# A change to a kernel

A Trainium2 kernel in raw Bass. Each change is traced through the code before it is run; then its result is given, and at the end why.

## The inputs

From the reference program:

~~~python
D_MODEL = 2048
BATCH = 1
SEQ = 256
DEPTH = 1
SGU_WIDTH = D_MODEL // 2
SGU_CHUNK = 128
SGU_GROUPS = 8
SGU_GROUP_DIM = SGU_WIDTH // SGU_GROUPS
HY_WIDTH = D_MODEL // 2
HY_ORDER = 2
HY_SHORT = 3
HY_EMB = 33
HY_BANDS = (HY_EMB - 1) // 2
HY_FILTER_HIDDEN = 64
HY_DIRS = 2
HY_DECAY_TARGET = 1e-2
HY_FAST_DECAY = 0.3
HY_SLOW_DECAY = 1.5
HY_FILTER_INIT_SCALE = 0.05
N_BRANCHES = 2
D_FF = 4 * D_MODEL
IN_WIDTH = 2 * SGU_WIDTH + (HY_ORDER + 1) * HY_WIDTH + N_BRANCHES * D_MODEL
N_MOD = 6
DEEPNORM_ALPHA = (2.0 * DEPTH) ** 0.25
DEEPNORM_BETA = (8.0 * DEPTH) ** -0.25
LN_EPS = 1e-5
DEPTH_2 = 2
PLE_DIM = 256
POOL_EXPAND = 2
E_POOL = POOL_EXPAND * D_MODEL
POOL_WINDOWS = (2, 4, 8, 16)
N_POOL_GROUPS = len(POOL_WINDOWS)
G_POOL = E_POOL // N_POOL_GROUPS
N_HEADS = D_MODEL // 128
Q_RANK = 512
KV_RANK = 512
NOPE_DIM = 128
ROPE_DIM = 64
V_DIM = 128
QK_DIM = NOPE_DIM + ROPE_DIM
E_MLA = N_HEADS * V_DIM
ROPE_THETA = 10000.0
Q_BLOCK = 128
NEG_INF = -1e30
def setup_inputs(seed=0):
    out = dict(first_inputs(seed))
    for name, value in second_inputs(seed + 1).items():
        if name != "x":
            out[name + "_2"] = value
    return out
def setup_inputs(seed=0):
    import zlib
    import numpy as np
    out = dict(_drawn_inputs(seed))
    spreads = {}
    factors = {'b_ada': 4.589,
     'b_in': 8.0,
     'sgu_ln_g': 8.0,
     'sgu_ln_b': 8.0,
     'sgu_b': 8.0,
     'hy_conv_b': 8.0,
     'hy_w1': 5.372,
     'hy_b1': 8.0,
     'hy_w2': 4.528,
     'hy_b2': 8.0,
     'hy_freq': 8.0,
     'hy_w3': 4.513,
     'b_o': 4.278,
     'b_m1': 8.0,
     'b_m2': 3.976,
     'post_norm_2': 2.74,
     'pool_scale_2': 3.306,
     'mla_q_norm_2': 5.577,
     'mla_kv_norm_2': 3.804,
     'ple_norm_2': 23.172}
    for name, (base, spread) in spreads.items():
        noise = np.random.default_rng([zlib.crc32(name.encode()), seed]).standard_normal(out[name].shape)
        drawn = base * np.exp(spread * noise) if base else spread * noise
        out[name] = __import__('jax').numpy.asarray(drawn.astype(out[name].dtype))
    for name, factor in factors.items():
        out[name] = (out[name] * factor).astype(out[name].dtype)
    return out
~~~

## The kernel

This version passes the check below. Parts that the changes do not touch are left out, as marked.

~~~python
from contextlib import ExitStack
import math
import numpy as np
import concourse.bass as bass
from concourse import mybir
from concourse.alu_op_type import AluOpType as ALU
F32 = mybir.dt.float32
F32R = mybir.dt.float32r
I32 = mybir.dt.int32
ACT = mybir.ActivationFunctionType
AX = mybir.AxisListType
ds = bass.ds
P = 128
S = 256
D = 2048
KT = D // P
W1 = D // 2
FF = 4 * D
CH = 512
UNIT = 2048
HALF = UNIT // 2
SLOTS = 4
# ... lines 23 to 26 left out
NOPE, ROPE, VD = 128, 64, 128
# ... lines 28 to 30 left out
HID = 64
# ... lines 32 to 43 left out
    dft = np.stack([cos_tf, -sin_tf, (cos_tf / S).T, (-sin_tf / S).T])
# ... lines 45 to 53 left out
        for to in range(S):
# ... lines 55 to 57 left out
    freq = (10000.0 ** (-np.arange(0, ROPE, 2, dtype=np.float32) / ROPE))[None, :]
# ... lines 59 to 76 left out
        self.first, self.rounds, self.chunks = first, rounds, chunks
# ... lines 78 to 82 left out
    def _line(self, of, i, at_least=False):
# ... lines 84 to 101 left out
    def half(self, i, j):
        return self._line(lambda r: 2 * self.kinds[:self.first + r * self.length + j].count("w"), i)
    def half_slot(self, j, half):
        return (2 * self.kinds[:self.first + j].count("w") + half) % SLOTS
# ... lines 106 to 108 left out
    for name, rounds, chunks in STREAM:
# ... lines 110 to 122 left out
def block_kernel(nc, a, out):
    ctx = ExitStack()
    ST = stages()
    def sem(name):
        return ctx.enter_context(nc.semaphore(name))
    ctx.enter_context(nc.sbuf_tensor("slab", [P, 207 * KB // 4], F32))
    def at(name, kb, shape, dt=F32):
        return nc.alloc_sbuf_tensor_at(name, [P, *shape], dt, offset=16512 + int(kb * KB))
    raw = [at(f"raw{i}", 8 * i, [UNIT]) for i in range(SLOTS)]
    w_hi = [at(f"w_hi{i}", 32 + 4 * i, [HALF], F32R) for i in range(SLOTS)]
    w_lo = [at(f"w_lo{i}", 48 + 4 * i, [HALF], F32R) for i in range(SLOTS)]
# ... lines 134 to 141 stand in the diff
    window = at("window", 140, [2, W1])
    w3 = at("w3", 148, [4 * W1])
# ... lines 144 to 151 left out
    spec_out = [at("spec_out0", 180, [4, CH]), at("spec_out1", 190, [4, CH])]
# ... lines 153 to 173 stand in the diff
    ln_b = at("ln_b", 160, [D])
# ... lines 175 to 212 left out
    y_fm = [at(f"y_fm{i}", 190 + 4 * i, [4, S]) for i in range(2)]
# ... lines 214 to 223 stand in the diff
    ones = at("ones", 204.125, [2])
# ... lines 225 to 233 left out
    freq = at("freq", 189, [ROPE // 2])
# ... lines 235 to 239 left out
    sm_max = at("sm_max", 206.75, [4, 2])
# ... lines 241 to 251 stand in the diff
    lo_split = sem("lo_split")
    first_done = sem("first_done")
    half_used = sem("half_used")
# ... lines 255 to 258 left out
    mod_ready = sem("mod_ready")
    pair_empty = sem("pair_empty")
    wide_empty = sem("wide_empty")
    fm_full = sem("fm_full")
    fm_empty = sem("fm_empty")
    fm_hi = sem("fm_hi")
    fm_lo = sem("fm_lo")
# ... lines 266 to 284 left out
    spec_copied = sem("spec_copied")
    spec_stored = [sem(f"spec_stored{i}") for i in range(2)]
    bias_full = [sem(f"bias_full{i}") for i in range(2)]
# ... lines 288 to 293 left out
    std_ready = sem("std_ready")
# ... lines 295 to 311 stand in the diff
    hy_gated = sem("hy_gated")
    gate_sig = sem("gate_sig")
    gate_stored = [sem(f"gate_stored{i}") for i in range(2)]
    gate_loaded = [sem(f"gate_loaded{i}") for i in range(2)]
    mix_ready = sem("mix_ready")
# ... lines 317 to 359 left out
    o_ready = sem("o_ready")
# ... lines 361 to 367 stand in the diff
    IN_COLS = ([W1, W1 + CH, 0, CH] + [2 * W1 + W1 * part_n + CH * b for b in range(2) for part_n in range(3)] +
               [5 * W1 + CH * n for n in range(8)])
    def chunk_end(st, i, c):
        pattern = "".join(f + r for f, r in st.chunks[:c + 1])
        return st.half(i, pattern.rindex("w")) + 2
# ... lines 373 to 387 left out
    def _(sync):
        def load(st, i, j, src):
            slot = st.slot(j)
            kind = st.pattern[j]
# ... lines 392 to 399 left out
            dst = raw[slot][:, 0:size]
            if len(src.shape) == 3:
                dst = dst.rearrange("p (k n) -> p k n", k=src.shape[1])
            sync.dma_start(dst, src).then_inc(raw_full[slot], 16)
        def by_chunk(w, q, col, kts=4, width=CH):
# ... lines 405 to 408 left out
        def ada(n, block_n):
# ... lines 410 to 418 stand in the diff
        for i in range(8):
# ... lines 420 to 422 left out
        chunk = 0
        kk = 0
        for name in ("in_vu", "in_h", "in_h2", "in_g"):
            st = ST[name]
            for i in range(st.rounds):
                w = 0
                for j, kind in enumerate(st.pattern):
                    if kind == "a":
                        load(st, i, j, ada(kk % 16, 2 + kk // 16))
# ... lines 432 to 438 stand in the diff
        st = ST["mix"]
        w = b = 0
        for j, kind in enumerate(st.pattern):
# ... lines 442 to 448 left out
        def rows(st, w):
            rounds(sync, st, lambda i: [load(st, i, j, by_row(w, i * st.length + j)) for j in range(st.length)])
        st = ST["w_o"]
# ... lines 452 to 486 left out
        st = ST["pool_g"]
# ... lines 488 to 502 left out
        st = ST["mla_in"]
# ... lines 504 to 520 left out
    def _(pool):
        steps = [0]
        def then(ins):
            steps[0] += 1
            ins.then_inc(g_step, 1)
            pool.wait_ge(g_step, steps[0])
# ... lines 527 to 531 left out
        def start_acc(b):
            buf = acc[ADA_ACC[b]]
            nc.gpsimd.memset(buf[:], 0.0).then_inc(acc_zeroed, 1)
            pool.wait_ge(acc_zeroed, b + 1)
            col = ADA_COLS[b] * D
            pool.dma_start(buf[0:1, :], a["b_ada"][:, col:col + D]).then_inc(acc_ready[ADA_ACC[b]], 16)
# ... lines 538 to 540 left out
        for it in range(4):
# ... lines 542 to 545 left out
            nc.gpsimd.tensor_tensor(h_bwd[:], h_fwd[:], h_bwd[:], ALU.subtract).then_inc(filt_sum, 1)
        pool.wait_ge(spec_mm, 4)
        pool.dma_start(sgu_g[:], a["sgu_ln_g"][0].partition_broadcast(P)).then_inc(sgu_consts, 16)
# ... lines 549 to 626 stand in the diff
            for g in range(2):
# ... lines 628 to 633 stand in the diff
        pool.wait_ge(fm_full, 12)
        pool.wait_ge(mix_ready, 4)
        pool.dma_start(ln_g[:], a["ln1_g"][0].partition_broadcast(P)).then_inc(ln_consts, 16)
        pool.dma_start(ln_b[:], a["ln1_b"][0].partition_broadcast(P)).then_inc(ln_consts, 16)
        def pre_add(bias, gate, ready):
            then(nc.gpsimd.tensor_tensor(bias[:], bias[:], gate[:], ALU.mult))
            for t in range(2):
                then(nc.gpsimd.tensor_scalar(res[:, t], res[:, t], ALPHA, 1.0, ALU.mult, ALU.mult))
                nc.gpsimd.tensor_tensor(res[:, t], res[:, t], bias[:], ALU.add).then_inc(pre_ready, 1)
        pool.wait_ge(mod_ready, 4)
# ... lines 644 to 677 left out
        pool.wait_ge(fm_full, 67)
        pool.dma_start(post_g1[:], a["post_norm_2"][1].partition_broadcast(P)).then_inc(post_in[1], 16)
    @block.tensor
    def _(pe):
        mm = nc.tensor.matmul
        def products(st, i, j, half, kt, hi, lo, banks, first, last, tiles=(0, 1)):
            slot = st.half_slot(j, half)
            pe.wait_ge(lo_split, st.half(i, j) + half + 1)
            for c in range(2):
                wh, wl = (w[slot][:, c * CH:(c + 1) * CH] for w in (w_hi, w_lo))
                k = kt + c if isinstance(kt, int) else kt[0]
# ... lines 689 to 695 stand in the diff
            if 1 in tiles:
                ins.then_inc(half_used, 1)
            elif last and half == 1:
                ins.then_inc(first_done, 1)
        def pair(m):
# ... lines 701 to 707 stand in the diff
            kt = 0
            for kind in "".join(st.chunks[c]):
# ... lines 710 to 715 stand in the diff
            slot = g % 2 if slot is None else slot
            if not isinstance(g, int) or g >= 2:
                pe.wait_ge(fm_empty, g - 1)
            for k in range(4):
                for t in range(2):
                    ins = nc.tensor.transpose(fm_ps[slot][:, k, t * P:(t + 1) * P],
                                              src[:, t, (4 * q + k) * P:(4 * q + k + 1) * P], ident[:])
            ins.then_inc(fm_full, 1)
        def wide_products(st, s, hi, lo, kts, jit=False, kt0=0):
            def body(i):
                j = 0
                for c, kinds in enumerate(st.chunks):
# ... lines 728 to 734 left out
                    for q, tiles in ([(q, (0, 1)) for q in range(whole)] +
                                     [(q, (t,)) for t in range(2) for q in range(whole, len(loads))]):
                        kt = 4 * (c % 2) + q if jit else kt0 + 4 * n + q
# ... lines 738 to 747 left out
        def turn_heads(g, q):
# ... lines 749 to 753 left out
            ins.then_inc(fm_full, 1)
        def ada_sum(b, bank):
            pe.wait_ge(ada_added, 16 * (b + 1))
            for k in range(KT):
                ins = mm(ps[:, bank, k:k + 1], acc[ADA_ACC[b]][:, k * P:(k + 1) * P], ones[:, 0:1],
                         start=True, stop=True)
            ins.then_inc(ada_summed, 1)
# ... lines 761 to 766 stand in the diff
        mm(ps[0:HID, 0, 0:S], w1[0:EMB, :], feats[0:EMB, :], start=True, stop=True).then_inc(hid_mm, 1)
        pe.wait_ge(hid_sin, 1)
        mm(ps[0:HID, 0, 0:S], w2[0:HID, :], hid_arg[0:HID, :], start=True, stop=True).then_inc(hid_mm, 1)
# ... lines 770 to 776 left out
        for it in range(4):
# ... lines 778 to 780 left out
            for d in range(2):
                for t in range(2):
                    col = (2 * d + o) * W1 + c * CH
# ... lines 784 to 807 left out
        def first_chunk(st, groups, kts=KT):
            for g in range(4):
                pe.wait_ge(fm_lo, groups + g + 1)
# ... lines 811 to 814 left out
        st = ST["in_vu"]
        pe.wait_ge(mod_ready, 2)
        first_chunk(st, 0)
        chunk(st, 0, 1, 1, 1, x_hi, x_lo)
        chunk(st, 1, 0, 2, 2, x_hi, x_lo)
        chunk(st, 1, 1, 3, 3, x_hi, x_lo)
# ... lines 821 to 827 stand in the diff
                ins = mm(ps[:, 4 + 2 * t + g // 4, (g % 4) * P:(g % 4 + 1) * P], sgu_wT[:, g],
                         vu[:, 0, t, g * P:(g + 1) * P], start=True, stop=True)
# ... lines 830 to 881 stand in the diff
        pe.wait_ge(mix_ready, 4)
        turn(11, mixed[1], 0)
        pe.wait_ge(pair_empty, 26)
# ... lines 885 to 888 left out
        st = ST["w_o"]
        pe.wait_ge(mod_ready, 4)
        pe.wait_ge(fm_empty, 12)
# ... lines 892 to 897 left out
        st = ST["m1a"]
# ... lines 899 to 925 left out
        st = ST["pool_u"]
# ... lines 927 to 990 left out
        st = ST["mla_in"]
# ... lines 992 to 997 left out
        st = ST["k_pe"]
        pe.wait_ge(pair_empty, 71)
        for half in range(2):
# ... lines 1001 to 1012 left out
        for name, which, kts, m in (("w_uq", 0, 6, 73), ("w_ukv", 1, 8, 79)):
# ... lines 1014 to 1091 left out
    def _(act):
        steps = [0]
        def then(ins):
            steps[0] += 1
            ins.then_inc(s_step, 1)
            act.wait_ge(s_step, steps[0])
        def round_unit(st, i, j):
            for half in range(2):
                h = st.half(i, j) + half
                if half == 0:
                    act.wait_ge(raw_full[st.slot(j)], st.landed(i, j))
                if not isinstance(h, int) or h >= SLOTS:
                    act.wait_ge(half_used, h - (SLOTS - 1))
# ... lines 1105 to 1111 stand in the diff
            for c, (front, rest) in enumerate(st.chunks):
                for n, kind in enumerate(front + rest):
                    if n == len(front):
                        hook(i, c)
                    if kind == "w":
                        round_unit(st, i, j)
# ... lines 1118 to 1123 stand in the diff
            group_read(g, s, read)
            group_round(g, s, hi)
        def group_read(g, s, read):
            y = y_fm[s % 2]
# ... lines 1128 to 1134 stand in the diff
                for k in range(4):
                    ins = read(k, y[:, k], ps_g[:, k])
            ins.then_inc(fm_empty, 1)
        def group_round(g, s, hi):
            act.wait_ge(fm_empty, g + 1)
            nc.scalar.copy(hi, y_fm[s % 2][:]).then_inc(fm_hi, 1)
# ... lines 1141 to 1147 left out
        def rows(name):
            return a[name].rearrange("a (k p) -> (a k) p", p=P)
        vectors = [
            (ident[:], a["k_ident"]), (rows_a[0:64, :], rows("b_m1")), (rows_a[64:96, :], rows("pre_norm_2")),
            (rows_a[96:128, :], rows("ple_norm_2")), (pos_i[0:2, :], rows("positions_2")),
            (rows_b[0:32, :], rows("pool_scale_2")), (rows_b[32:36, :], rows("mla_q_norm_2")),
            (rows_b[36:40, :], rows("mla_kv_norm_2")), (rows_b[40:48, :], a["sgu_b"][0]),
# ... lines 1155 to 1160 stand in the diff
            (freq[:], a["k_freq"][0].partition_broadcast(P)), (w3[0:HID, :], a["hy_w3"][0]),
# ... lines 1162 to 1167 left out
        for dst, src in vectors:
            act.dma_start(dst, src).then_inc(vectors_in, 16)
        for n, (dst, src) in enumerate(matrices):
# ... lines 1171 to 1182 left out
        for it in range(4):
            act.wait_ge(spec_mm, it + 1)
            slot = 1 - it % 2
            if it >= 2:
                act.wait_ge(spec_stored[slot], 16)
            to = spec_out[slot][:].rearrange("p a n -> p (a n)")
# ... lines 1189 to 1191 left out
        def in_vu(i, c):
# ... lines 1193 to 1195 left out
            act.wait_ge(mod_ready, 2)
            act.wait_ge(spec_stored[1], 32)
            for q in range(4):
                group(q, q, x_hi[:, 4 * q:4 * q + 4, :], affine(mod[:, 1], mod[:, 0], q))
        def gelu(n):
            act.wait_ge(pair_empty, n + 1)
            part = vu[:, n // 2, :, (n % 2) * CH:(n % 2 + 1) * CH]
            nc.scalar.activation(part, part, ACT.Gelu).then_inc(gelu_done, 1)
# ... lines 1204 to 1233 stand in the diff
            act.wait_ge(gate_sig, n + 1)
            act.dma_start(gate_dram[:, n * CH:(n + 1) * CH].rearrange("(t p) n -> p t n", p=P), gate_out[n % 2][:]) \
                .then_inc(gate_stored[n % 2], 16)
        def in_g(i, c):
            n = 2 * i + c
# ... lines 1239 to 1259 stand in the diff
        run(ST["mix"], 0, mix_hook)
        st = ST["w_o"]
        run(st, 0, lambda i, c: [group(g, g, x_hi[:, 4 * (g - 8):4 * (g - 7), :], None) for g in (10, 11)]
# ... lines 1263 to 1271 left out
        def root_of_var(n):
            for t in range(2):
# ... lines 1274 to 1276 left out
                nc.scalar.activation(rstd[:, 0, t:t + 1], rstd[:, 0, t:t + 1], ACT.Sqrt, scale=1.0 / D,
                                     bias=eps[:, 1:2]).then_inc(std_ready, 1)
# ... lines 1279 to 1474 left out
    def _(dve):
        steps = [0]
        tt, tsc, stt = nc.vector.tensor_tensor, nc.vector.tensor_scalar, nc.vector.scalar_tensor_tensor
        def then(ins):
            steps[0] += 1
            ins.then_inc(v_step, 1)
            dve.wait_ge(v_step, steps[0])
# ... lines 1482 to 1498 left out
        def run(st, i, hook, ada=None, before=None):
            j = n_a = 0
            if before and isinstance(i, int) and i == 0:
                before()
            for c, (front, rest) in enumerate(st.chunks):
                for n, kind in enumerate(front + rest):
                    if n == len(front):
                        hook(i, c)
                    if kind == "w":
                        rest_unit(st, i, j)
                    else:
                        block_n, kk = ada(i, n_a)
                        add_ada(st, i, j, block_n, kk)
                        n_a += 1
                    j += 1
                if not rest:
                    hook(i, c)
        def no(i, c):
            pass
        def group_rest(s, hi, lo):
            dve.wait_ge(fm_hi, s + 1)
            tt(lo, y_fm[s % 2][:], hi.bitcast(F32), ALU.subtract).then_inc(fm_lo, 1)
        dve.wait_ge(vectors_in, 16 * N_VECTORS)
        nc.vector.tensor_copy(pos_f[0:2, :], pos_i[0:2, :]).then_inc(pos_ready, 1)
# ... lines 1523 to 1528 stand in the diff
        then(tt(cond[:], sig_c[:], fm_b[:, COL["c"]:COL["c"] + KT], ALU.mult))
        def sine_arg(buf, n, k):
            then(tsc(n, buf, INV_2PI, MAGIC, ALU.mult, ALU.add))
# ... lines 1532 to 1535 left out
        def hidden(layer):
            dve.wait_ge(hid_mm, layer + 1)
            bias = fm_b[0:HID, COL["b1"] + layer:COL["b1"] + layer + 1]
            freq = fm_b[0:HID, COL["freq"]:COL["freq"] + 1]
# ... lines 1540 to 1555 left out
        st = ST["ada"]
        for i in range(8):
# ... lines 1558 to 1563 left out
            if i == (1, 3, 4, 5)[3]:
                dve.wait_ge(ada_summed, 1)
# ... lines 1566 to 1571 stand in the diff
        def in_vu(i, c):
            if i or c:
# ... lines 1574 to 1576 left out
            tsc(mod[:, 1], ps[:, 1, 0:KT], 1.0, None, ALU.add).then_inc(mod_ready, 1)
            for q in range(4):
# ... lines 1579 to 1589 stand in the diff
            out_of_pair(ST["in_g"], n // 2, n % 2, 10 + n, gate_out[n % 2][:])
        st = ST["in_vu"]
# ... lines 1592 to 1603 left out
        def sgu_norm2():
# ... lines 1605 to 1607 left out
            for t in range(2):
# ... lines 1609 to 1611 left out
                tt(v, v, sgu_b[:], ALU.add).then_inc(vn_ready, 1)
        def in_h(i, c):
            n = 2 * i + c
# ... lines 1615 to 1621 stand in the diff
                sgu_norm2()
        st = ST["in_h"]
        for i in range(2):
            run(st, i, in_h, lambda i, n: (2, 8 + 4 * i + n))
        def sgu_gate():
            dve.wait_ge(gelu_done, 4)
            for t in range(2):
                dve.wait_ge(sgu_mm, t + 1)
                for g in range(8):
                    u = vu[:, 1, t, g * P:(g + 1) * P]
                    ins = stt(out=u, in0=ps[:, 4 + 2 * t + g // 4, (g % 4) * P:(g % 4 + 1) * P],
# ... lines 1633 to 1639 stand in the diff
        def multiply(n):
# ... lines 1641 to 1665 stand in the diff
                gate_out_(n - 1)
# ... lines 1667 to 1669 left out
                regate(n // 2 - 1)
# ... lines 1671 to 1676 stand in the diff
        st = ST["mix"]
        def mix_out(i, branch):
            n = i % 2
            dve.wait_ge(half_used, chunk_end(ST["mix"], 0, 2 * i + branch))
            banks = ps[:, 2 * branch:2 * branch + 2, :]
            if branch == 0:
                dve.wait_ge(gate_loaded[n], 32 * (i // 2 + 1))
                if i >= 2:
                    dve.wait_ge(fm_full, 8 + i - 1)
                tt(mixed[n][:], banks, gate_in[n][:, 0], ALU.mult).then_inc(pair_empty, 1)
            else:
                tt(mix_b[:], banks, gate_in[n][:, 1], ALU.mult).then_inc(pair_empty, 1)
                dve.wait_ge(pair_empty, 18 + 2 * i + 2)
                tt(mixed[n][:], mixed[n][:], mix_b[:], ALU.add).then_inc(mix_ready, 1)
        def mix_hook(_, n):
            i, c = n // 2, n % 2
# ... lines 1693 to 1701 stand in the diff
                mix_out(i - 1, 1)
                if i >= 2:
                    group_rest(8 + i - 2, x_hi[:, 4 * (i - 2):4 * (i - 1), :], x_lo[:, 4 * (i - 2):4 * (i - 1), :])
# ... lines 1705 to 1729 left out
        def copy_pair(st, i, c, slot, to, free=None):
# ... lines 1731 to 1736 left out
        st = ST["w_o"]
# ... lines 1738 to 2006 left out
~~~

## The check

Each version is built for the chip and then run in the instruction-level simulator with its race detector on. The run must end, and the outputs must be finite and agree with the reference within bounds. A version can fail by a data race, a semaphore race, a deadlock, NaN or inf, wrong values, a read of memory that it has not written, or a refusal by the build. The simulator fills memory that was never written with NaN and refuses most reads of bytes that still belong to an earlier tile.

## Change 1, to the kernel above

~~~diff
--- before.py
+++ after.py
@@ -134,8 +134,8 @@
     res = at("res", 64, [2, D])
     x_hi = at("x_hi", 80, [KT, S], F32R)
     x_lo = at("x_lo", 96, [KT, S], F32R)
-    ya_hi = at("ya_hi", 64, [W1 // P, S], F32R)
-    ya_lo = at("ya_lo", 72, [W1 // P, S], F32R)
+    ya_hi = at("ya_hi", 148, [W1 // P, S], F32R)
+    ya_lo = at("ya_lo", 156, [W1 // P, S], F32R)
     acc = [at("ada_acc0", 112, [D]), at("ada_acc1", 120, [D])]
     dft = at("dft", 128, [4, 2, S])
     sgu_wT = at("sgu_wT", 136, [8, P])
@@ -153,21 +153,16 @@
     vu = at("vu", 140, [2, 2, W1])
     sgu_g = at("sgu_g", 156, [W1])
     sgu_b = at("sgu_b", 160, [W1])
-    zh_out = [at(f"zh_out{i}", 164 + 4 * i, [2, CH]) for i in range(2)]
-    shift = [at(f"shift{i}", 64 + 8 * i, [2, 2, CH]) for i in range(2)]
-    conv_w = at("conv_w", 172, [4, CH])
+    z_fm = [at(f"z_fm{i}", 176 + 4 * i, [4, S]) for i in range(2)]
+    hy = [at(f"hy{i}", 64 + 100 * i, [3, 4, S]) for i in range(2)]
+    hy_r = [at(f"hy_r{i}", 64 + 100 * i, [3, 4, S], F32R) for i in range(2)]
+    hy_tm = at("hy_tm", 76, [2, CH])
     spec = at("spec", 136, [4, CH])
-    prod = at("prod", 144, [4, CH])
-    part = at("part", 152, [2, CH])
-    hy_v = [at(f"hy_v{i}", 156 + 12 * i, [2, CH]) for i in range(2)]
-    hy_x = [at(f"hy_x{i}", 160 + 4 * i, [2, CH]) for i in range(2)]
-    yb_hi = at("yb_hi", 172, [W1 // P, S], F32R)
-    yb_lo = at("yb_lo", 180, [W1 // P, S], F32R)
-    gate_out = [at(f"gate_out{i}", 180 + 4 * i, [2, CH]) for i in range(2)]
-    skip = at("skip", 188, [CH])
-    gate_in = [at(f"gate_in{i}", 136 + 8 * i, [2, 2, CH]) for i in range(2)]
-    mixed = [at(f"mixed{i}", 152 + 4 * i, [2, CH]) for i in range(2)]
-    mix_b = at("mix_b", 160, [2, CH])
+    prod_re = at("prod_re", 144, [2, CH])
+    gate_out = [at("gate_out0", 184, [2, CH]), at("gate_out1", 176, [2, CH])]
+    gate_in = [at("gate_in0", 136, [2, 2, CH]), at("gate_in1", 180, [2, 2, CH])]
+    mixed = [at("mixed0", 144, [2, CH]), at("mixed1", 164, [2, CH])]
+    mix_b = at("mix_b", 76, [2, CH])
     normed = at("normed", 136, [2, D])
     bias_o = at("bias_o", 128, [D])
     ln_g = at("ln_g", 152, [D])
@@ -214,10 +209,12 @@
     sgu_raw = at("sgu_raw", 190, [8, P])
     rows_a = at("rows_a", 194, [P])
     rows_b = at("rows_b", 194.5, [P])
+    rows_c = at("rows_c", 195, [P])
     bias_bc = [at(f"bias_bc{i}", 198 + 2 * i, [CH]) for i in range(2)]
     ident = at("ident", 202, [P])
     fm_a = at("fm_a", 202.5, [P])
     fm_b = at("fm_b", 203, [P])
+    fm_c = at("fm_c", 189.5, [120])
     mod = at("mod", 203.5, [6, KT])
     cond = at("cond", 204, [KT])
     sig_c = at("sig_c", 204.0625, [KT])
@@ -241,11 +238,11 @@
     sm_sum = at("sm_sum", 206.78125, [4, 2])
     sm_inv = at("sm_inv", 206.8125, [4, 2])
     ss = at("ss", 206.84375, [2, 2])
-    COL = dict(pool_scale=0, q_norm=32, kv_norm=36, sgu_b=40, c=48, ln1_g=64, ln1_b=80, b1=96, b2=97, freq=98)
+    COL = dict(pool_scale=0, q_norm=32, kv_norm=36, sgu_b=40, c=48, ln1_g=64, ln1_b=80, b1=96, b2=97, freq=98, skip=100)
+    CONV = dict(z=0, w=24, b=96)
     ps = ctx.enter_context(nc.psum_tensor("ps", [P, 8, CH], F32))
     fm_ps = [ps[:, 4 + 2 * g:6 + 2 * g, :].rearrange("p a (b s) -> p (a b) s", s=S) for g in range(2)]
     spec_dram = nc.dram_tensor("spec_dram", [2, 2, P, 4 * CH], F32).ap()
-    conv_dram = nc.dram_tensor("conv_dram", [6, P, 2 * CH], F32).ap()
     gate_dram = nc.dram_tensor("gate_dram", [S, 2 * D], F32).ap()
     raw_full = [sem(f"raw_full{i}") for i in range(SLOTS)]
     hi_split = sem("hi_split")
@@ -295,17 +292,11 @@
     vn_ready = sem("vn_ready")
     sgu_mm = sem("sgu_mm")
     sgu_out = sem("sgu_out")
-    shifted = [sem(f"shifted{i}") for i in range(2)]
-    edges_set = sem("edges_set")
-    row_set = sem("row_set")
-    conv_read = sem("conv_read")
+    z_fm_ready = sem("z_fm_ready")
     conv_done = sem("conv_done")
-    conv_w_in = sem("conv_w_in")
-    conv_stored = sem("conv_stored")
-    hy_v_in = sem("hy_v_in")
-    hy_x_in = [sem(f"hy_x_in{i}") for i in range(2)]
+    tm_full = sem("tm_full")
+    tm_ready = sem("tm_ready")
     spec_in = sem("spec_in")
-    skip_in = sem("skip_in")
     hy_f = sem("hy_f")
     hy_prod = sem("hy_prod")
     hy_i = sem("hy_i")
@@ -361,7 +352,7 @@
     out_stored = sem("out_stored")
     RES_END = 10
     block = ctx.enter_context(nc.Block())
-    N_VECTORS = 15
+    N_VECTORS = 19
     ADA_COLS = [0, 1, 3, 2, 4, 5]
     ADA_ACC = [0, 1, 1, 0, 1, 0]
     ADA_NTH = [1, 1, 2, 2, 3, 3]
@@ -410,9 +401,9 @@
             col = ADA_COLS[block_n] * D
             return w_ada[:, ds(n, 1), col:col + D]
         def load_bias(n, col):
-            slot = n % 2 if isinstance(n, int) else None
+            slot = n % 2
             if n >= 2:
-                sync.wait_ge(pair_empty, n - 1)
+                sync.wait_ge(pair_empty, min(n - 1, 3) if n <= 11 else n - 1)
             sync.dma_start(bias_bc[slot][:], a["b_in"][0, col:col + CH].partition_broadcast(P)) \
                 .then_inc(bias_full[slot], 16)
         st = ST["ada"]
@@ -432,7 +423,7 @@
                         kk += 1
                         continue
                     load(st, i, j, by_chunk(w_in, w % 4, IN_COLS[chunk]))
-                    if w % 4 == 2:
+                    if w % 4 == 2 and name in ("in_vu", "in_g"):
                         load_bias(chunk, IN_COLS[chunk])
                     w += 1
                     chunk += w % 4 == 0
@@ -549,78 +540,30 @@
         pool.dma_start(sgu_b[:], a["sgu_ln_b"][0].partition_broadcast(P)).then_inc(sgu_consts, 16)
         pool.wait_ge(mod_ready, 2)
         start_acc(2)
-        def load_conv_w(n):
-            col = IN_COLS[4 + n] - 2 * W1
-            pool.dma_start(conv_w[:, 0:3], a["hy_conv_w"][0, :, col:col + CH].partition_broadcast(P)) \
-                .then_inc(conv_w_in, 16)
-            pool.dma_start(conv_w[:, 3], a["hy_conv_b"][0, col:col + CH].partition_broadcast(P)) \
-                .then_inc(conv_w_in, 16)
-        def load_block(n, dst, done):
-            pool.dma_start(dst.rearrange("p t n -> p (t n)"), conv_dram[n]).then_inc(done, 16)
+        start_acc(3)
         def load_spec(n):
             b, o = n // 2, n % 2
-            for slot in range(2 if n == 0 else 0):
-                pool.wait_ge(spec_stored[slot], 32)
             pool.dma_start(spec[:].rearrange("p a n -> p (a n)"), spec_dram[o, b]).then_inc(spec_in, 16)
-        def load_skip(n):
-            b, o = n // 2, n % 2
-            pool.dma_start(skip[:], a["hy_skip"][0, o, b * CH:(b + 1) * CH].partition_broadcast(P)) \
-                .then_inc(skip_in, 16)
-        pool.wait_ge(fm_full, 4)
-        for i in range(2):
-            nc.gpsimd.memset(shift[i][96:P, 1, 1], 0.0).then_inc(edges_set, 1)
-        load_conv_w(0)
-        for n in range(6):
-            if n == 1:
-                start_acc(3)
-            if n == 3:
-                pool.wait_ge(vn_ready, 2)
-                pool.wait_ge(conv_stored, 32)
-                load_block(0, hy_v[0][:], hy_v_in)
-                load_block(1, hy_x[0][:], hy_x_in[0])
-            if n == 4:
-                pool.wait_ge(fm_full, 6)
-                load_spec(0)
-                load_skip(0)
-            pool.wait_ge(conv_w_in, 32 * (n + 1))
-            pool.wait_ge(shifted[n % 2], 64 * (n // 2 + 1))
-            now, before, after = zh_out[n % 2][:], shift[n % 2][:, 0], shift[n % 2][:, 1]
-            nc.gpsimd.memset(shift[n % 2][0:1, 0, 0], 0.0).then_inc(row_set, 1)
-            pool.wait_ge(row_set, n + 1)
-            w = [conv_w[:, j:j + 1, :].to_broadcast([P, 2, CH]) for j in range(4)]
-            nc.gpsimd.tensor_tensor(before, before, w[0], ALU.mult)
-            nc.gpsimd.tensor_tensor(after, after, w[2], ALU.mult)
-            then(nc.gpsimd.tensor_tensor(now, now, w[1], ALU.mult))
-            nc.gpsimd.tensor_tensor(before, before, now, ALU.add).then_inc(conv_read, 1)
-            pool.wait_ge(conv_read, n + 1)
-            then(nc.gpsimd.tensor_tensor(before, before, after, ALU.add))
-            nc.gpsimd.tensor_tensor(before, before, w[3], ALU.add).then_inc(conv_done, 1)
-            pool.wait_ge(conv_done, n + 1)
-            pool.dma_start(conv_dram[n].rearrange("p (t n) -> p t n", t=2), before).then_inc(conv_stored, 16)
-            if n < 5:
-                load_conv_w(n + 1)
-            if n == 4:
-                pool.wait_ge(conv_stored, 64)
-                load_block(2, hy_x[1][:], hy_x_in[1])
-        load_block(3, hy_v[1][:], hy_v_in)
+        for slot in range(2):
+            pool.wait_ge(spec_stored[slot], 32)
+        pool.wait_ge(fm_full, 6)
+        load_spec(0)
         pool.wait_ge(mod_ready, 3)
         start_acc(4)
-        for n in range(1, 4):
-            pool.wait_ge(hy_prod, n)
-            load_spec(n)
-            pool.wait_ge(hy_gated, n)
-            load_skip(n)
-            if n == 1:
-                pool.wait_ge(conv_stored, 96)
-                load_block(4, hy_x[0][:], hy_x_in[0])
-            if n == 2:
-                load_block(5, hy_x[1][:], hy_x_in[1])
+        pool.wait_ge(hy_i, 1)
+        load_spec(1)
+        pool.wait_ge(fm_full, 7)
+        load_spec(2)
+        pool.wait_ge(hy_i, 2)
+        load_spec(3)
         for i in range(4):
             if i >= 2:
                 pool.wait_ge(mix_ready, i - 1)
             if i < 2:
-                pool.wait_ge(hy_prod if i == 0 else hy_gated, 4)
+                pool.wait_ge(fm_full, 8)
                 pool.wait_ge(gate_stored[i], 48)
+                if i:
+                    pool.wait_ge(gate_stored[0], 64)
             if i == 2:
                 for g in range(2):
                     pool.wait_ge(gate_stored[g], 64)
@@ -628,6 +571,7 @@
                 pool.dma_start(gate_in[i % 2][:, g],
                                gate_dram[:, g * D + i * CH:g * D + (i + 1) * CH].rearrange("(t p) n -> p t n", p=P)) \
                     .then_inc(gate_loaded[i % 2], 16)
+        pool.wait_ge(hy_gated, 4)
         pool.dma_start(bias_o[:], a["b_o"][0].partition_broadcast(P)).then_inc(bias_o_in, 16)
         pool.wait_ge(half_used, end(ST["mix"]))
         pool.dma_start(res[:], a["x"][0].rearrange("(t p) n -> p t n", p=P)).then_inc(x_again, 16)
@@ -689,7 +633,8 @@
                 start, stop = (first and c == 0, last and c == 1) if isinstance(kt, int) else (first, last)
                 for t in tiles:
                     bank = banks(c, t)
-                    xh, xl = (x[:, k, t * P:(t + 1) * P] for x in (hi, lo))
+                    xh, xl = (x(k)[:, t * P:(t + 1) * P] if callable(x) else x[:, k, t * P:(t + 1) * P]
+                              for x in (hi, lo))
                     mm(bank, xh, wl, start=start, stop=False)
                     mm(bank, xh, wh, start=False, stop=False)
                     ins = mm(bank, xl, wh, start=False, stop=stop)
@@ -701,7 +646,7 @@
             return lambda c, t: ps[:, 2 * m + t, :]
         def wide(half):
             return lambda c, t: ps[:, 4 * t + 2 * half + c, :]
-        def chunk(st, i, c, m, m_static, hi, lo, kts=KT):
+        def chunk(st, i, c, m, m_static, hi, lo, kts=KT, middle=None):
             j = sum(len(f + r) for f, r in st.chunks[:c])
             if not isinstance(m, int) or m >= 2:
                 pe.wait_ge(pair_empty, m - 1)
@@ -710,6 +655,30 @@
                 if kind == "w":
                     for half in range(2):
                         products(st, i, j, half, kt, hi, lo, pair(m_static % 2), kt == 0, kt + 2 == kts)
+                        kt += 2
+                    if middle and kt == KT // 2:
+                        middle()
+                j += 1
+        def chunk_fm(st, i, c, m):
+            j = sum(len(f + r) for f, r in st.chunks[:c])
+            pe.wait_ge(pair_empty, m - 1)
+            kt = 0
+            for kind in "".join(st.chunks[c]):
+                if kind == "w":
+                    for half in range(2):
+                        slot = st.half_slot(j, half)
+                        pe.wait_ge(lo_split, st.half(i, j) + half + 1)
+                        for e in range(2):
+                            k = kt + e
+                            for ct in range(4):
+                                wh, wl = (w[slot][:, e * CH + ct * P:e * CH + (ct + 1) * P] for w in (w_hi, w_lo))
+                                to = ps[:, 2 * (m % 2) + ct // 2, ct % 2 * S:(ct % 2 + 1) * S]
+                                mm(to, wl, x_hi[:, k, :], start=k == 0 and ct % 2 == 0, stop=False,
+                                   skip_group_check=True)
+                                mm(to, wh, x_hi[:, k, :], start=False, stop=False, skip_group_check=True)
+                                ins = mm(to, wh, x_lo[:, k, :], start=False, stop=k == KT - 1,
+                                         skip_group_check=True)
+                        ins.then_inc(half_used, 1)
                         kt += 2
                 j += 1
         def turn(g, src, q, slot=None):
@@ -761,6 +730,7 @@
         pe.wait_ge(vectors_in, 16 * N_VECTORS)
         nc.tensor.transpose(ps[:, 4, 0:P], rows_a[:], ident[:])
         nc.tensor.transpose(ps[:, 4, P:2 * P], rows_b[:], ident[:])
+        nc.tensor.transpose(ps[:, 4, 3 * P:3 * P + 120], rows_c[0:120, :], ident[0:120, 0:120])
         pe.wait_ge(pos_ready, 1)
         nc.tensor.transpose(ps[:, 4, 2 * P:2 * P + 2], pos_f[0:2, :], ident[0:2, 0:2]).then_inc(setup_tr, 1)
         pe.wait_ge(hidden_in, 64)
@@ -821,7 +791,7 @@
         st = ST["in_h"]
         for i in range(2):
             for c in range(2):
-                chunk(st, i, c, 4 + 2 * i + c, c, x_hi, x_lo)
+                chunk_fm(st, i, c, 4 + 2 * i + c)
         pe.wait_ge(vn_ready, 2)
         for t in range(2):
             for g in range(8):
@@ -830,52 +800,62 @@
             ins.then_inc(sgu_mm, 1)
         st = ST["in_h2"]
         for c in range(2):
-            chunk(st, 0, c, 8 + c, c, x_hi, x_lo)
+            chunk_fm(st, 0, c, 8 + c)
         pe.wait_ge(sgu_out, 1)
         turn(4, vu[:, 1], 0)
         turn(5, vu[:, 1], 1)
         pe.wait_ge(fm_empty, 5)
         ada_sum(2, 4)
-        def forward(n):
+        def turn_signal(n):
             b, o = n // 2, n % 2
             if n == 0:
-                pe.wait_ge(mod_ready, 3)
                 pe.wait_ge(fm_empty, 6)
+            if o == 0:
+                pe.wait_ge(conv_done, 3 * b + 1)
             else:
                 pe.wait_ge(hy_gated, n)
-            if o == 0:
-                pe.wait_ge(hy_v_in, 16 * (b + 1))
+            for t in range(2):
+                for ct in range(4):
+                    ins = nc.tensor.transpose(ps[:, 6 + t, ct * P:(ct + 1) * P], hy[b][:, 0, ct, t * P:(t + 1) * P],
+                                              ident[:])
+            ins.then_inc(tm_full, 1)
+        def forward(n):
+            pe.wait_ge(tm_ready, n + 1)
+            if n == 0:
+                pe.wait_ge(mod_ready, 3)
+            else:
+                pe.wait_ge(hy_gated, n)
             for m in range(2):
                 for f in range(2):
                     for t in range(2):
-                        ins = mm(ps[:, 4 + 2 * m + f, :], dft[:, m, t, f * P:(f + 1) * P], hy_v[b][:, t, :],
+                        ins = mm(ps[:, 4 + 2 * m + f, :], dft[:, m, t, f * P:(f + 1) * P], hy_tm[:, t, :],
                                  start=t == 0, stop=t == 1)
             ins.then_inc(hy_f, 1)
         def inverse(n):
             pe.wait_ge(hy_prod, n + 1)
-            for t in range(2):
-                for m in range(2):
+            for ct in range(4):
+                for m, part in enumerate((prod_re[:], spec[:, 2:4])):
                     for f in range(2):
-                        ins = mm(ps[:, 4 + t, :], dft[:, 2 + m, f, t * P:(t + 1) * P], prod[:, 2 * m + f, :],
-                                 start=m + f == 0, stop=m + f == 2)
-            ins.then_inc(hy_i, 1)
+                        ins = mm(ps[:, 4 + ct // 2, ct % 2 * S:(ct % 2 + 1) * S], part[:, f, ct * P:(ct + 1) * P],
+                                 dft[:, 2 + m, f, :], start=m + f == 0, stop=m + f == 2)
+            ins.then_inc(fm_full if n % 2 else hy_i, 1)
         st = ST["in_g"]
         for n in range(8):
-            chunk(st, n // 2, n % 2, 10 + n, n, x_hi, x_lo)
+            chunk(st, n // 2, n % 2, 10 + n, n, x_hi, x_lo,
+                  middle=(lambda n=n: turn_signal(n // 2)) if n % 2 == 0 else None)
             if n % 2 == 0:
                 forward(n // 2)
             else:
                 inverse(n // 2)
-        turn(6, hy_v[0], 0, slot=1)
+        def yb(part):
+            return lambda k: hy_r[k // 4][:, part, k % 4, :]
         st = ST["mix"]
         pe.wait_ge(fm_lo, 6)
         for i in range(4):
             chunk(st, 0, 2 * i, i * 2 + 18, 0, ya_hi, ya_lo, W1 // P)
             if i == 0:
-                pe.wait_ge(hy_gated, 4)
-                turn(7, hy_v[1], 0, slot=0)
                 pe.wait_ge(fm_lo, 8)
-            chunk(st, 0, 2 * i + 1, i * 2 + 19, 1, yb_hi, yb_lo, W1 // P)
+            chunk(st, 0, 2 * i + 1, i * 2 + 19, 1, yb(1), yb(2), W1 // P)
             if i:
                 pe.wait_ge(mix_ready, i)
                 turn(8 + i - 1, mixed[(i - 1) % 2], 0)
@@ -1105,7 +1085,7 @@
                 n = st.size // 2
                 nc.scalar.copy(w_hi[st.half_slot(j, half)][:, 0:n], raw[st.slot(j)][:, half * n:(half + 1) * n]) \
                     .then_inc(hi_split, 1)
-        def run(st, i, hook, before=None):
+        def run(st, i, hook, before=None, tail=None):
             j = 0
             if before and isinstance(i, int) and i == 0:
                 before()
@@ -1118,6 +1098,8 @@
                     j += 1
                 if not rest:
                     hook(i, c)
+                if tail:
+                    tail(i, c)
         def no(i, c):
             pass
         def group(g, s, hi, read):
@@ -1128,7 +1110,7 @@
             act.wait_ge(fm_full, g + 1)
             if s >= 2:
                 act.wait_ge(fm_lo, s - 1)
-            ps_g = fm_ps[1 - g % 2 if g in (6, 7) else g % 2]
+            ps_g = fm_ps[g % 2]
             if read is None:
                 ins = nc.scalar.copy(y[:], ps_g)
             else:
@@ -1155,6 +1137,10 @@
             (rows_b[48:64, :], rows("c")), (rows_b[64:80, :], rows("ln1_g")), (rows_b[80:96, :], rows("ln1_b")),
             (rows_b[96:97, 0:HID], a["hy_b1"]), (rows_b[97:98, 0:HID], a["hy_b2"]),
             (rows_b[98:99, 0:HID], a["hy_freq"]),
+            (rows_b[100:116, :], a["hy_skip"][0].rearrange("o (k p) -> (o k) p", p=P)),
+            (rows_c[0:24, :], rows("b_in")[2 * W1 // P:5 * W1 // P]),
+            (rows_c[24:96, :], a["hy_conv_w"][0].rearrange("j (k p) -> (j k) p", p=P)),
+            (rows_c[96:120, :], rows("hy_conv_b")),
         ]
         matrices = [
             (feats[0:EMB, :], a["k_feats"]), (w1[0:EMB, :], a["hy_w1"][0]), (w2[0:HID, :], a["hy_w2"][0]),
@@ -1204,30 +1190,39 @@
         st = ST["in_vu"]
         for i in range(2):
             run(st, i, in_vu)
-        def shift_tokens(n):
-            act.wait_ge(pair_empty, 4 + n + 1)
+        def conv_column(name, n, ct, tap=0):
+            col = CONV[name] + 24 * tap + n % 3 * (W1 // P) + n // 3 * 4 + ct
+            return fm_c[:, col:col + 1]
+        def conv_center(n):
+            act.wait_ge(half_used, chunk_end(ST["in_h"], n // 2, n % 2) if n < 4 else chunk_end(ST["in_h2"], 0, n - 4))
+            act.wait_ge(pair_empty, 4 + n)
+            if n >= 2:
+                act.wait_ge(conv_done, n - 1)
             if n == 0:
-                act.wait_ge(edges_set, 2)
-            if n >= 2:
-                act.wait_ge(conv_stored, 16 * (n - 1))
-            z, to, done = zh_out[n % 2], shift[n % 2], shifted[n % 2]
-            act.dma_start(to[1:P, 0], z[0:P - 1]).then_inc(done, 16)
-            act.dma_start(to[0:1, 0, 1], z[P - 1:P, 0]).then_inc(done, 16)
-            act.dma_start(to[0:P - 1, 1], z[1:P]).then_inc(done, 16)
-            act.dma_start(to[P - 1:P, 1, 0], z[0:1, 1]).then_inc(done, 16)
+                act.wait_ge(fm_full, 4)
+            z = z_fm[n % 2]
+            for ct in range(4):
+                ins = nc.scalar.activation(z[:, ct], ps[:, 2 * (n % 2) + ct // 2, ct % 2 * S:(ct % 2 + 1) * S],
+                                           ACT.Identity, bias=conv_column("z", n, ct))
+            ins.then_inc(pair_empty, 1)
+            act.wait_ge(pair_empty, 5 + n)
+            for ct in range(4):
+                ins = nc.scalar.activation(hy[n // 3][:, n % 3, ct], z[:, ct], ACT.Identity,
+                                           scale=conv_column("w", n, ct, 1), bias=conv_column("b", n, ct))
+            ins.then_inc(z_fm_ready, 1)
         def sgu_std(i, c):
             n = 2 * i + c
             if n == 0:
                 gelu(3)
             else:
-                shift_tokens(n - 1)
+                conv_center(n - 1)
             if n == 2:
                 act.wait_ge(var_ready, 1)
                 nc.scalar.activation(rstd[:, 0], rstd[:, 0], ACT.Sqrt).then_inc(std_ready, 1)
         st = ST["in_h"]
         for i in range(2):
             run(st, i, sgu_std)
-        run(ST["in_h2"], 0, lambda i, c: shift_tokens(3 + c))
+        run(ST["in_h2"], 0, lambda i, c: conv_center(3 + c))
         def gate(n):
             act.wait_ge(pair_empty, 10 + n + 1)
             nc.scalar.activation(gate_out[n % 2][:], gate_out[n % 2][:], ACT.Sigmoid).then_inc(gate_sig, 1)
@@ -1239,21 +1234,28 @@
             if n == 0:
                 for q in range(2):
                     group_read(4 + q, 4 + q, None)
-                shift_tokens(5)
+                conv_center(5)
             else:
                 gate(n - 1)
             if n == 3:
-                act.wait_ge(conv_stored, 96)
                 for q in range(2):
                     group_round(4 + q, 4 + q, ya_hi[:, 4 * q:4 * q + 4, :])
+            if n == 5:
+                yb_round(0)
+        def signal_copy(n):
+            act.wait_ge(tm_full, n + 1)
+            nc.scalar.copy(hy_tm[:], ps[:, 6:8, :]).then_inc(tm_ready, 1)
+        def yb_round(b):
+            act.wait_ge(hy_gated, 2 * b + 2)
+            nc.scalar.copy(hy_r[b][:, 1], hy[b][:, 0]).then_inc(fm_hi, 1)
         st = ST["in_g"]
         for i in range(4):
-            run(st, i, in_g)
+            run(st, i, in_g, tail=lambda i, c: signal_copy(i) if c == 0 else None)
         def mix_hook(_, c):
             if c == 0:
                 gate(7)
-            if c < 2:
-                group(6 + c, 6 + c, yb_hi[:, 4 * c:4 * c + 4, :], None)
+            if c == 0:
+                yb_round(1)
             elif c % 2 == 0 and c >= 4:
                 i = c // 2 - 2
                 group(8 + i, 8 + i, x_hi[:, 4 * i:4 * i + 4, :], None)
@@ -1523,6 +1525,7 @@
         dve.wait_ge(setup_tr, 1)
         then(nc.vector.tensor_copy(pos[:], ps[:, 4, 2 * P:2 * P + 2]))
         nc.vector.tensor_copy(fm_a[:], ps[:, 4, 0:P])
+        nc.vector.tensor_copy(fm_c[:], ps[:, 4, 3 * P:3 * P + 120])
         nc.vector.tensor_copy(fm_b[:], ps[:, 4, P:2 * P]).then_inc(vectors_out, 1)
         dve.wait_ge(vectors_out, 1)
         dve.wait_ge(c_sig, 1)
@@ -1566,6 +1569,8 @@
                 nc.vector.tensor_copy(mod[:, 0], ps[:, 6, 0:KT]).then_inc(mod_ready, 1)
         def out_of_pair(st, i, c, m, out_):
             dve.wait_ge(half_used, chunk_end(st, i, c))
+            if m == 10:
+                dve.wait_ge(pair_empty, 10)
             dve.wait_ge(bias_full[m % 2], 16 * (m // 2 + 1))
             bias = bias_bc[m % 2][:].unsqueeze(1).to_broadcast([P, 2, CH])
             tt(out_, ps[:, 2 * (m % 2):2 * (m % 2) + 2, :], bias, ALU.add).then_inc(pair_empty, 1)
@@ -1579,11 +1584,19 @@
                 group_rest(q, x_hi[:, 4 * q:4 * q + 4, :], x_lo[:, 4 * q:4 * q + 4, :])
         def vu_out(m):
             out_of_pair(ST["in_vu"], m // 2, m % 2, m, vu[:, m // 2, :, (m % 2) * CH:(m % 2 + 1) * CH])
-        def zh_out_(n):
-            st, i = (ST["in_h"], n // 2) if n < 4 else (ST["in_h2"], 0)
-            if n >= 2:
-                dve.wait_ge(conv_read, n - 1)
-            out_of_pair(st, i, n % 2, 4 + n, zh_out[n % 2][:])
+        def conv_sides(n):
+            dve.wait_ge(z_fm_ready, n + 1)
+            z, to = z_fm[n % 2], hy[n // 3]
+            col = n % 3 * (W1 // P) + n // 3 * 4
+            for tap in (0, 2):
+                for ct in range(4):
+                    o, i = to[:, n % 3, ct], z[:, ct]
+                    o, i = (o[:, 1:S], i[:, 0:S - 1]) if tap == 0 else (o[:, 0:S - 1], i[:, 1:S])
+                    w = CONV["w"] + 24 * tap + col + ct
+                    ins = stt(out=o, in0=i, scalar=fm_c[:, w:w + 1], in1=o, op0=ALU.mult, op1=ALU.add)
+                if tap == 0:
+                    then(ins)
+            ins.then_inc(conv_done, 1)
         def gate_out_(n):
             if n >= 2:
                 dve.wait_ge(gate_stored[n % 2], 16 * (n // 2))
@@ -1615,7 +1628,7 @@
             if n == 0:
                 vu_out(3)
             else:
-                zh_out_(n - 1)
+                conv_sides(n - 1)
             if n == 1:
                 sgu_norm()
             if n == 3:
@@ -1633,7 +1646,7 @@
                               scalar=fm_b[:, COL["sgu_b"] + g:COL["sgu_b"] + g + 1], in1=u, op0=ALU.add, op1=ALU.mult)
             ins.then_inc(sgu_out, 1)
         def in_h2(i, c):
-            zh_out_(3 + c)
+            conv_sides(3 + c)
             if c == 0:
                 sgu_gate()
         run(ST["in_h2"], 0, in_h2)
@@ -1641,25 +1654,37 @@
             dve.wait_ge(hy_f, n + 1)
             dve.wait_ge(spec_in, 16 * (n + 1))
             re, im = ps[:, 4:6, :], ps[:, 6:8, :]
-            k_re, k_im, o_re, o_im = spec[:, 0:2], spec[:, 2:4], prod[:, 0:2], prod[:, 2:4]
-            tt(o_re, re, k_re, ALU.mult)
-            then(tt(part[:], im, k_im, ALU.mult))
-            then(tt(o_re, o_re, part[:], ALU.subtract))
-            tt(o_im, re, k_im, ALU.mult)
-            then(tt(part[:], im, k_re, ALU.mult))
-            tt(o_im, o_im, part[:], ALU.add).then_inc(hy_prod, 1)
+            k_re, k_im = spec[:, 0:2], spec[:, 2:4]
+            tt(prod_re[:], re, k_re, ALU.mult)
+            then(tt(hy_tm[:], im, k_im, ALU.mult))
+            tt(prod_re[:], prod_re[:], hy_tm[:], ALU.subtract)
+            tt(k_im, re, k_im, ALU.mult)
+            then(tt(hy_tm[:], im, k_re, ALU.mult))
+            tt(k_im, k_im, hy_tm[:], ALU.add).then_inc(hy_prod, 1)
         def regate(n):
-            dve.wait_ge(hy_i, n + 1)
-            dve.wait_ge(skip_in, 16 * (n + 1))
-            dve.wait_ge(hy_x_in[n % 2], 16 * (n // 2 + 1))
-            y = hy_v[n // 2][:]
-            then(tt(y, y, skip[:].unsqueeze(1).to_broadcast([P, 2, CH]), ALU.mult))
-            then(tt(y, y, ps[:, 4:6, :], ALU.add))
-            tt(y, y, hy_x[n % 2][:], ALU.mult).then_inc(hy_gated, 1)
+            b, o = n // 2, n % 2
+            if o:
+                dve.wait_ge(fm_full, 7 + b)
+            else:
+                dve.wait_ge(hy_i, b + 1)
+                dve.wait_ge(conv_done, 3 * b + 3)
+            for ct in range(4):
+                y, col = hy[b][:, 0, ct], COL["skip"] + 8 * o + 4 * b + ct
+                ins = stt(out=y, in0=y, scalar=fm_b[:, col:col + 1], in1=ps[:, 4 + ct // 2, ct % 2 * S:(ct % 2 + 1) * S],
+                          op0=ALU.mult, op1=ALU.add)
+            if o:
+                ins.then_inc(fm_empty, 1)
+                dve.wait_ge(fm_empty, 7 + b)
+            else:
+                then(ins)
+            tt(hy[b][:, 0], hy[b][:, 0], hy[b][:, 1 + o], ALU.mult).then_inc(hy_gated, 1)
+        def yb_rest(b):
+            dve.wait_ge(fm_hi, 7 + b)
+            tt(hy_r[b][:, 2], hy[b][:, 0], hy_r[b][:, 1].bitcast(F32), ALU.subtract).then_inc(fm_lo, 1)
         def in_g(i, c):
             n = 2 * i + c
             if n == 0:
-                zh_out_(5)
+                conv_sides(5)
                 dve.wait_ge(ada_summed, 3)
                 nc.vector.tensor_copy(mod[:, 2], ps[:, 4, 0:KT]).then_inc(mod_ready, 1)
             else:
@@ -1671,6 +1696,8 @@
             if n == 3:
                 for q in range(2):
                     group_rest(4 + q, ya_hi[:, 4 * q:4 * q + 4, :], ya_lo[:, 4 * q:4 * q + 4, :])
+            if n == 5:
+                yb_rest(0)
         st = ST["in_g"]
         for i in range(4):
             run(st, i, in_g, lambda i, n: (3, 4 * i + n))
@@ -1693,9 +1720,7 @@
             if n == 0:
                 gate_out_(7)
                 regate(3)
-            if n < 2:
-                dve.wait_ge(gate_stored[n], 64)
-                group_rest(6 + n, yb_hi[:, 4 * n:4 * n + 4, :], yb_lo[:, 4 * n:4 * n + 4, :])
+                yb_rest(1)
             if c == 1:
                 mix_out(i, 0)
             elif i:
~~~

### Trace

1. Hunks in order.
- Buffers: ya_hi/ya_lo move to 148/156. zh_out, shift, conv_w, prod, part, hy_v, hy_x, yb_hi/yb_lo and skip go. z_fm (176, 180), hy/hy_r (64, 164), hy_tm (76), prod_re (144) arrive, and gate_out, gate_in, mixed, mix_b move.
- rows_c at 195, fm_c at 189.5. COL gains skip, CONV is new, conv_dram goes.
- Semaphores: z_fm_ready, tm_full, tm_ready replace the shift, conv_w, conv_stored, hy_v_in, hy_x_in and skip_in sets. N_VECTORS becomes 19.
- sync: load_bias wait becomes `min(n - 1, 3) if n <= 11 else n - 1`, and it is called only for in_vu and in_g.
- pool: the convolution and block loads go; load_spec and gate_in waits are rewritten.
- PE: callable operands, `middle`, chunk_fm, rows_c transpose, turn_signal, a feature-major inverse, yb operands.
- ACT: `tail`, four vector loads, conv_center, signal_copy, yb_round.
- DVE: fm_c copy, pair_empty 10 wait at m == 10, conv_sides, new product, regate, yb_rest.

2. Do the new vectors fill rows_c? Rows 0:24 take b_in rows 16..39, 24:96 take 3 x 24 conv weights, and 96:120 the conv bias, 120 in all. The transpose reads `rows_c[0:120, :]` and writes columns 384..503 of bank 4, inside 512. Four entries were added and N_VECTORS rose by four. The fm_c copy precedes the fm_b copy that increments vectors_out. This closes.

3. Are the conv columns right? For n=4: part 1, b=1, so z column = 8+4+ct. IN_COLS[8] is 2*W1 + W1 + CH, which is row 28 of b_in, or 12 after subtracting 16. They agree. Tap 0 reads z[t-1] for t>=1 and tap 2 reads z[t+1] for t<=254, so both edges are zero padded.

4. Does chunk_fm accumulate properly with two groups in one bank? At k=0, ct=0 has start=True and clears the bank. ct=1 has start=False; by the Trainium skill's page on PSUM, a matmul without first_mm overwrites where the bit is clear, then adds. ct=2 starts the next bank. Columns are disjoint and ct=0's bits are not cleared again. The results are sound.

5. Does pair_empty count straight? vu_out(0..3) on DVE gives 4. conv_center(0) waits pair_empty 4 and gives 5; conv_center(5) waits 9 and gives 10. Then `if m == 10: dve.wait_ge(pair_empty, 10)` comes before DVE's next increment, to 11. PE's chunk_fm for m=8 waits 7, and chunk m=10 waits 9. Increments from the two engines are ordered.

6. The z_fm ring: conv_center(2) waits conv_done 1, from conv_sides(0), which frees z_fm[0]. conv_sides(n) waits z_fm_ready n+1. Both hooks run in matching order (act n calls conv_center(n-1), dve n calls conv_sides(n-1)), so no cycle appears here.

7. z_fm[1] (180..184) overlies spec_out0 (180..188). The last slot-0 store is it=3; ACT's printed wait is `spec_stored[1], 32`, and only pool prints a wait on spec_stored[0] at 32. The old gate_out0 lay on the same bytes, and its printed waits show no such order either. Some lines between are left out, so this remains a possible race and not an established one.

8. Is the load_bias address reuse safe? n=10 uses slot 0, last read by vu_out(2), which brings pair_empty to 3. n=11 uses slot 1, last read by vu_out(3), which brings it to 4, while the wait is 3. Many weight slots have been reloaded by then, and those reloads need splits that DVE makes after vu_out(3); the exact waits in load are left out. No failure is shown here.

9. Do the bias_full counts still match the loads? The loads are now
`if w % 4 == 2 and name in ("in_vu", "in_g"): load_bias(chunk, IN_COLS[chunk])`
and `chunk` still advances through in_h and in_h2. Each chunk has four "w" units, so one load per chunk: n = 0, 1, 2, 3, then 10..17.
Slot 0 receives n = 0, 2, 10, 12, 14, 16, giving bias_full[0] = 16, 32, 48, 64, 80, 96.
Before the change the even loads 0, 2, 4, 6, 8, 10 gave 96 exactly at n=10.

10. The reader is unchanged context in the diff: `dve.wait_ge(bias_full[m % 2], 16 * (m // 2 + 1))`. First trips: m=0 needs 16, m=2 needs 32, m=3 needs 32 on slot 1; all are met. The next caller is gate_out_(0), through `out_of_pair(ST["in_g"], n // 2, n % 2, 10 + n, ...)`, so m=10. It needs bias_full[0] >= 16*(5+1) = 96.
After load n=10 the value is 48. Raising it further needs load n=12, which sits behind `sync.wait_ge(pair_empty, 11)`. pair_empty stands at 10, and the eleventh increment is the one attached to the very tt that DVE has not issued.

11. Can another increment fill the gap? Every load that increments bias_full in the printed lines is load_bias on sync. sync issues in program order and blocks at n=12 at the latest, so later sync work cannot run. Could ACT raise pair_empty to 11? gate(0) itself waits pair_empty 11, and conv_center stops at 10. PE's chunk m=12 waits pair_empty 11 as well. The mix products on DVE come later in the same blocked stream. Nobody supplies either count, so DVE and sync wait on each other for ever.

12. Remaining places, briefly. inverse increments hy_i for even n and fm_full for odd, giving fm_full 7 and 8; regate waits fm_full 7+b, consistent. fm_hi reaches 7 and 8 from yb_round, after the ya rounds at 5 and 6. spec[:, 2:4] is rewritten by k_im only after the k_im product is read; its k_re multiplication uses spec[:, 0:2], which survives. None is met before the block in step 10.

13. Weighing: the spec_out0 overlap is only possible, resting on unprinted order. The bias_full shortfall, 48 against 96 with the next load tied to pair_empty 11, holds on every schedule. The run is expected to stop at the first gate chunk of in_g, as a deadlock.

Verdict before the run: it deadlocks (chance of passing: 3 in 100).

### Result

The version failed with a data race.

~~~text
RaceCondition: Single-core race (core 0)
WRITE(z_fm1_86) without proper synchronization with prior op READ(spec_out0_80) that updates spec_stored0 to 32, but this WRITE only waited on spec_stored0 >= 16. The prior op is SDMA packets on HWDGE queue of Activation (qActDynamicHW) engines 0,1,2,3,4,5,6,7,8,9,10,11,12,13,14,15 (#30 on engine 0).
Prior Instruction I-12720 : ACT DMACopy wait:S[spec_copied]>=4 out=[dt.float32@spec_dram_set+786432:[[2048, 128], [1, 2048]]] in=[dt.float32@spec_out0_80_set:[[2048, 128], [1, 2048]]] queue=qActDynamicHW mode=Copy oob_is_err=True cce_op=AluOpType.bypass single_packet=False ant_dge_precooked=True  update:S[spec_stored0]+=16
Current Instruction I-12901 : ACT Activation wait:S[pair_empty]>=5 out=[dt.float32@z_fm1_86_set:[[1024, 128], [1, 256]]] in=[dt.float32@ps_set+1024:[[4096, 128], [1, 256]], dt.float32@fm_c_164_set+8:[[120, 128], [1, 1]], 1, 0] func=ActivationFunctionType.Identity 
~~~

## Trying a fix

Step 7's possible overlap is real: ACT's conv_center(1) writes z_fm1 knowing only spec_stored0 >= 16, while the fourth store takes it to 32. ACT must wait for 32, which z_fm_ready passes on to gate_out0. Steps 9 to 11's bias count and mix_b under res need mending too.

~~~diff
--- before.py
+++ after.py
@@ -404,5 +404,5 @@
             slot = n % 2
             if n >= 2:
-                sync.wait_ge(pair_empty, min(n - 1, 3) if n <= 11 else n - 1)
+                sync.wait_ge(pair_empty, min(n - 1, 4) if n <= 11 else n - 1)
             sync.dma_start(bias_bc[slot][:], a["b_in"][0, col:col + CH].partition_broadcast(P)) \
                 .then_inc(bias_full[slot], 16)
@@ -575,4 +575,5 @@
         pool.dma_start(bias_o[:], a["b_o"][0].partition_broadcast(P)).then_inc(bias_o_in, 16)
         pool.wait_ge(half_used, end(ST["mix"]))
+        pool.wait_ge(mix_ready, 4)
         pool.dma_start(res[:], a["x"][0].rearrange("(t p) n -> p t n", p=P)).then_inc(x_again, 16)
         pool.wait_ge(fm_full, 12)
@@ -1201,4 +1202,6 @@
             if n == 0:
                 act.wait_ge(fm_full, 4)
+            if n == 1:
+                act.wait_ge(spec_stored[0], 32)
             z = z_fm[n % 2]
             for ct in range(4):
@@ -1572,5 +1575,5 @@
             if m == 10:
                 dve.wait_ge(pair_empty, 10)
-            dve.wait_ge(bias_full[m % 2], 16 * (m // 2 + 1))
+            dve.wait_ge(bias_full[m % 2], 16 * (m // 2 + 1 if m < 4 else m // 2 - 2))
             bias = bias_bc[m % 2][:].unsqueeze(1).to_broadcast([P, 2, CH])
             tt(out_, ps[:, 2 * (m % 2):2 * (m % 2) + 2, :], bias, ALU.add).then_inc(pair_empty, 1)
~~~

Both slot-0 stores end before z_fm1 is written. The gate chunks then ask for 48, 64, 80 and 96, which loads 10 to 17 supply, and load 11 waits for vu_out(3). The res load, whose bytes include mix_b at 76, now waits for mix_ready 4, the last read of mix_b; that read needs nothing from res. No printed wait forms a cycle. Overlaps with buffers in left-out lines remain the chief risk. Chance of passing: 77 in 100.

The patched version failed with a data race.

~~~text
RaceCondition: Single-core race (core 0)
WRITE(hy_tm_91) without proper synchronization with prior op READ(hy_tm_91) which is DVE instruction #279, but this WRITE is only synchronized with DVE instructions through #278.
Prior Instruction I-16442 : DVE TensorTensor wait:S[v_step]>=44 out=[dt.float32@prod_re_93_set:[[1024, 128], [1, 1024]]] in=[dt.float32@prod_re_93_set:[[1024, 128], [1, 1024]], dt.float32@hy_tm_91_set:[[1024, 128], [1, 1024]]] op=AluOpType.subtract 
Current Instruction I-16444 : DVE TensorTensor out=[dt.float32@hy_tm_91_set:[[1024, 128], [1, 1024]]] in=[dt.float32@ps_set+3072:[[4096, 128], [1, 1024]], dt.float32@spec_92_set:[[2048, 128], [1, 1024]]] op=AluOpType.mult  update:S[v_step]++1
~~~

### A second try, on top of the first

The run no longer reports the first fault: it gets past the write of z_fm1 and now stops in multiply, on a race that the first one hid. DVE instruction #279 is the subtract that updates prod_re and reads hy_tm. I-16444 multiplies im by k_re and writes hy_tm. The last wait on DVE's own counter, v_step >= 44, sits before #279, so the writer is synchronised only through #278. Between the two stands only the product into k_im, which waits for nothing. The old lines had then around that subtract, and the change dropped it; the same scratch is still reused. A repair has to make the second write of hy_tm wait for the subtract's read. Restoring then there supplies this; on the k_im product it would serve too, but only one is needed.

~~~diff
--- before.py
+++ after.py
@@ -1661,5 +1661,5 @@
             tt(prod_re[:], re, k_re, ALU.mult)
             then(tt(hy_tm[:], im, k_im, ALU.mult))
-            tt(prod_re[:], prod_re[:], hy_tm[:], ALU.subtract)
+            then(tt(prod_re[:], prod_re[:], hy_tm[:], ALU.subtract))
             tt(k_im, re, k_im, ALU.mult)
             then(tt(hy_tm[:], im, k_re, ALU.mult))
~~~

The subtract raises v_step and DVE waits for it, so hy_tm has been read before it is written again. The counter lives in then, so later targets follow. The remaining reuses are ordered by printed waits: hy_f and hy_prod around hy_tm, hy_gated and fm_hi before the yb planes, fm_full before mixed0 takes the bytes of prod_re. A later race with a buffer in a left-out line is the main danger left. Chance of passing: 80 in 100.

The patched version passed the check.

The run confirms that both races are gone; no chip ran it. The patch cures them; the product into `k_im` now also waits for the subtract, which it does not itself need. `min(n - 1, 4)` is more than load 10 needs, since `vu_out(2)` brings pair_empty to 3. The pool's later wait for `mix_ready` 4, ahead of the `ln_g` load, is now redundant. The count, `mix_b` and `min` hunks were never tested alone: the need of the first two rests on the printed lines, and that of `min` is not proven.

## Why change 1 failed

By the Trainium skill's DMA page, only the full count shows that a DMA has landed; issue order on ACT's queue does not. A chip could therefore store overwritten filter values in `spec_dram`. Before the change DVE's `gate_out[0]` took these bytes later, by a chain not printed in full. The second fault's rule is the detector's: here DVE's rewrite of `hy_tm` needs a wait or an explicit drain behind its own earlier read.

The trace in hindsight. Step 7 found the pair of buffers and the missing wait, then left it as "a possible race and not an established one". Step 13 ranked it below the deadlock. The race detector needs no unlucky schedule, only an absent order, and `conv_center(1)` runs in in_h, before in_g.

The deadlock of steps 9 to 11 is sound arithmetic, 48 available against 96 needed at m = 10. The failing version stopped before it and the patched version mends the count, so the deadlock itself was never run.

Step 8 noticed that load 11 waits for one count less than its slot's last reader gives, and argued an order through the weight slots. The patched version asks for 4; whether that was needed is not shown.

Step 12 cleared the spectral product too quickly. It followed the values of `spec` and passed over the dropped `then` on the subtraction that reads `hy_tm`. The first try missed this too, and the run then met it.

The trace lists the move of `mix_b` in step 1 and never checks it. The pool's load of `res` waited on `half_used`, which shows that PE is done, while DVE's last `mix_out` waits for that same point before it writes and reads `mix_b`. Nothing printed held the load behind it. The patched version adds that order, and no run met the gap.

To carry over. When a buffer moves onto bytes that a DMA reads, check that its first writer is ordered behind the last store's full semaphore count, not an earlier store's. Rank such a gap by where it is met, since the race detector reports it before a later deadlock. When a change drops a wait between two uses of one scratch buffer, check the rewrite against the earlier read, even on one engine.
